# A change to a kernel

A Trainium2 kernel in raw Bass. Each change is traced through the code before it is run; then its result is given, and at the end why.

## The inputs

From the reference program:

~~~python
D_MODEL = 1024
BATCH = 1
SEQ = 256
DEPTH = 2
MEM_LEN = 256
DA_HEADS = 8
DA_HEAD_DIM = 64
DA_V_DIM = 2 * DA_HEAD_DIM
DA_WIDTH = DA_HEADS * DA_V_DIM
QK_WIDTH = DA_HEADS * 2 * DA_HEAD_DIM
LAMBDA_INIT_SCALE = 0.1
CONV_WIDTH = 512
CONV_K = 3
MEM_HEADS = 4
MEM_HEAD_DIM = 128
MEM_WIDTH = MEM_HEADS * MEM_HEAD_DIM
N_BRANCH = 3
ROPE_THETA = 10000.0
Q_BLOCK = 128
N_EXPERTS = 16
N_GROUPS = 4
EXPERTS_PER_GROUP = N_EXPERTS // N_GROUPS
TOP_K = 2
D_FF_EXPERT = 512
EXPERT_BLOCK = 128
LN_EPS = 1e-5
RMS_EPS = 1e-5
DEEPNORM_ALPHA = (2 * DEPTH) ** 0.25
DEEPNORM_BETA = (8 * DEPTH) ** -0.25
IN_SIZES = (QK_WIDTH, QK_WIDTH, DA_WIDTH, CONV_WIDTH, CONV_WIDTH, CONV_WIDTH, MEM_WIDTH, N_BRANCH * D_MODEL)
IN_COLS = sum(IN_SIZES)
IN_SPLITS = tuple(sum(IN_SIZES[:i + 1]) for i in range(len(IN_SIZES) - 1))
CTX_LEN = 256
GRID_W = 64
HEAD_DIM = 64
A_Q_HEADS = 6
A_KV_HEADS = 2
F_GROUPS = 4
F_GROUP_CH = 64
C_Q_HEADS = 6
C_KV_HEADS = 2
WINDOW = 128
NORM_EPS = 1e-6
def setup_inputs(seed=0):
    out = dict(first_inputs(seed))
    for name, value in second_inputs(seed + 1).items():
        if name != "x":
            out[name + "_2"] = value
    return out
def setup_inputs(seed=0):
    import zlib
    import numpy as np
    out = dict(_drawn_inputs(seed))
    spreads = {}
    factors = {'mem': 3.428,
     'lambda_q1': 8.0,
     'lambda_k1': 2.909,
     'lambda_q2': 6.58,
     'lambda_k2': 6.841,
     'diff_subln_g': 8.0,
     'w_mem_kv': 3.347,
     'w_br_mem': 3.481,
     'router_bias': 8.0,
     'b_ada_2': 3.621,
     'g_mix_2': 4.895,
     'q_norm_2': 8.0,
     'k_norm_2': 8.0,
     'sink_2': 8.0}
    for name, (base, spread) in spreads.items():
        noise = np.random.default_rng([zlib.crc32(name.encode()), seed]).standard_normal(out[name].shape)
        drawn = base * np.exp(spread * noise) if base else spread * noise
        out[name] = __import__('jax').numpy.asarray(drawn.astype(out[name].dtype))
    for name, factor in factors.items():
        out[name] = (out[name] * factor).astype(out[name].dtype)
    return out
~~~

## The kernel

This version passes the check below. Parts that the changes do not touch are left out, as marked.

~~~python
from contextlib import ExitStack, contextmanager
import math
import concourse.bass as bass
from concourse import mybir
ALU = mybir.AluOpType
ACT = mybir.ActivationFunctionType
F32 = mybir.dt.float32
I32 = mybir.dt.int32
AX_X = mybir.AxisListType.X
P = 128
D = 1024
DC = D // P
# ... lines 13 to 18 left out
CC = CONV // P
# ... lines 20 to 30 left out
KH = DC // 2
DOWN_PLACES = ((2, 0, 1, 5), (2, 1, 5, 0))
X_BANKS, CTX_TURN_BANKS = ((7, 0), (3, 2)), ((7, 6), (3, 2))
# ... lines 34 to 37 left out
LATE_SLOTS = [(2, 0, 1, 3, 4, 5)[i % 6] for i in range(3 + 2 + FU2 + 6)]
# ... lines 39 to 69 left out
class Counts:
# ... lines 71 to 78 left out
    def next(self, name, n=1):
        self.k[name] = self.k.get(name, 0) + n
        return self.value(name)
    @contextmanager
    def loop(self, eng, n, name):
        key = f"{self.engine} {name}"
        steps = LOOP_STEPS.get(key, {})
        before = dict(self.k)
        with eng.Fori(0, n) as i:
            self.loops.append((i, steps))
            yield i
            self.loops.pop()
# ... lines 91 to 96 left out
def build(nc, a, out):
    ctx = ExitStack()
    with ctx:
# ... lines 100 to 111 left out
        s_loaded = [sem(f"slot{i}_loaded") for i in range(RING)]
        s_free = sem("slots_free")
        s_full = {"act": sem("psum_full_for_act"), "dve": sem("psum_full_for_dve")}
# ... lines 115 to 156 left out
        s_first = sem("first_product_copied")
# ... lines 158 to 162 left out
        s_unit_read = sem("unit_products_read")
# ... lines 164 to 182 left out
        ring = sb("ring", [P, RING, TILE])
# ... lines 184 to 189 left out
        before = sb("before", [P, P])
# ... lines 191 to 221 left out
        def view(start, *shape):
# ... lines 223 to 228 left out
            elif len(shape) == 3:
# ... lines 230 to 285 left out
        late_rows = view(6144, TC, D)
# ... lines 287 to 308 left out
        down_rows = [ff[:, 4 * i:4 * i + 4, 0:T] for i in range(2 * TC)]
# ... lines 310 to 322 left out
        bank = [banks[:, i, :] for i in range(8)]
        block = ctx.enter_context(nc.Block())
        def lncol(which, l, c, n=1):
            return vecA[:, ds(16 * which + 8 * l + c, n)]
        def row_parts(ap):
            return ap.rearrange("p (q t) -> p q t", t=T)
# ... lines 329 to 331 left out
        def _(sp):
# ... lines 333 to 340 left out
            def tile(src, slot=None, start=0):
                s = at[0] % RING if slot is None else slot
# ... lines 343 to 346 left out
            for l in range(DEPTH):
# ... lines 348 to 381 left out
                if l == DEPTH - 1:
                    sp.wait_ge(s_ctx, 1)
                    for tc in range(TC):
                        sp.dma_start(XR[:, tc, :, T:2 * T], row_parts(a["ctx_2"][tc * P:tc * P + P, :])) \
# ... lines 386 to 422 left out
            late = list(LATE_SLOTS)
            for c in range(3):
                tile(a["w_in_2"][3 + c], late.pop(0))
            for c in range(2):
                tile(a["w_out_2"][2 + c], late.pop(0))
            for u in range(FU2):
                tile(a["w_ffn_2"][FU2 + u], late.pop(0))
            for b, (c0, kh) in enumerate(DOWN_BLOCKS):
                for half in range(2):
                    tile(a["w_down_late"][2 * b + half][:, 0:2 * kh * 512], late.pop(0))
# ... lines 433 to 473 left out
        def pairs2(l):
            us = []
            for kind in (0, 1):
                for hp in range(3):
                    for qb in range(TC):
                        us.append((kind, hp, qb, 0, 4))
                    if tokens2(l) > T:
                        for qb in range(TC, 2 * TC):
                            us.append((kind, hp, qb, TC, 2))
# ... lines 483 to 492 left out
        def _(pe):
# ... lines 494 to 498 left out
            def mm(out, weights, moving, start, stop, more=False):
                ins = nc.tensor.matmul(out, weights, moving, start=start, stop=stop)
                if unsent[0] and (more or not stop):
                    ins.then_inc(s_free, unsent[0])
                    unsent[0] = 0
                return ins
# ... lines 505 to 508 left out
            def free(b):
                if b in last:
                    pe.wait_ge(*last.pop(b))
# ... lines 512 to 527 left out
            def next_tile(slot=None):
                s = at[0] % RING if slot is None else slot
                at[0] += 1
                pe.wait_ge(s_loaded[s], C.next(f"loaded{s}", 16))
                return s
            def used(n=1):
                unsent[0] += n
            def slot(s, k, n):
                return ring[:, s, 0:k * n].rearrange("p (k n) -> p k n", k=k)
            def feature_product(w, chunk, src, nt, who, kc=DC, normed=False, turned=False):
                b = ring_bank(who)
                for k in range(kc):
                    if normed:
                        pe.wait_ge(s_norm, C.next("norm"))
                    if turned:
                        row_chunk(k)
# ... lines 544 to 554 left out
            def tile_features(src, nt, who, kc=DC, width=512, fresh=False):
                s = next_tile()
                for c in range(width // P):
                    if fresh and c == 0:
                        fresh_product(slot(s, kc, width))
                    else:
                        feature_product(slot(s, kc, width), c, src, nt, who, kc)
                used()
            def unit(src, sums, summed=0, between=None, last_but_one=None, kh=KH, width=512):
                if kh == KH:
                    wa, wb = (slot(next_tile(), DC, 512) for half in range(2))
                else:
                    w_ = slot(next_tile(), CC, D)
                    wa, wb = w_[:, :, 0:512], w_[:, :, 512:D]
                lo, hi, first, second = slice(0, kh), slice(kh, 2 * kh), slice(0, P), slice(P, T)
                n = C.next("unit_read", 6) - 6
                def product(b, rows, w):
                    free(b)
                    for c in range(0, 512, width):
                        for k in range(kh):
                            ins = mm(bank[b][:, c:c + width], rows[:, k, :], w[:, k, c:c + width],
                                     start=(k == 0), stop=(k == kh - 1), more=(c + width < 512))
                    return ins
# ... lines 578 to 582 left out
                product(0, src[:, lo, first], wa[:, lo, :]).then_inc(s_full["act"], 1)
                last[0] = (s_first, C.next("first"))
                handed(product(1, src[:, hi, first], wa[:, hi, :]), 1, 1)
# ... lines 586 to 589 left out
                handed(product(3, sums[:, 3 * kh:4 * kh, :], wb[:, hi, :]), 3, 4)
                tile_sum_ready()
                handed(product(5, sums[:, 0:kh, :], wa[:, lo, :]), 5, 5)
                tile_sum_ready()
                handed(product(2, sums[:, 2 * kh:3 * kh, :], wb[:, lo, :]), 2, 3)
                tile_sum_ready()
                handed(product(6, sums[:, 1 * kh:2 * kh, :], wb[:, hi, :]), 6, 2)
# ... lines 597 to 599 left out
                handed(product(4, src[:, hi, second], wa[:, hi, :]), 4, 6)
                used(2 if kh == KH else 1)
            def token_blocks(src):
                w = slot(next_tile(), CC, D)
# ... lines 604 to 677 left out
            def row_chunk(k):
# ... lines 679 to 682 left out
            def rows_turned(row, banks_):
                by_vector, by_act = banks_
                pe.wait_ge(s_late_rows_v, C.next("late_rows_v"))
                free(by_vector)
                for j in range(4):
                    ins = nc.tensor.transpose(bank[by_vector][:, j * P:j * P + P],
                                              row[:, 2 + j // 2, (j % 2) * P:(j % 2) * P + P], ident[:])
                ins.then_inc(s_full["dve"], 1)
                last[by_vector] = (s_late_norm_v, C.next("late_norm_v", KH))
                pe.wait_ge(s_late_rows_a, C.next("late_rows_a"))
                free(by_act)
                for j in range(4):
                    ins = nc.tensor.transpose(bank[by_act][:, j * P:j * P + P],
                                              row[:, j // 2, (j % 2) * P:(j % 2) * P + P], ident[:])
                ins.then_inc(s_full["act"], 1)
                last[by_act] = (s_late_norm_a, C.next("late_norm_a", KH))
            def expert_pair(pr, take, done):
# ... lines 700 to 709 left out
                for b, i in ((0, 0), (1, 2)):
                    free(b)
                    w = [slot(take(i + e), DC, FF1) for e in range(2)]
# ... lines 713 to 725 left out
                w = [slot(take(4 + e), FF1 // P, D) for e in range(2)]
# ... lines 727 to 742 left out
                pe.wait_ge(*last.pop(0))
                all_read()
            def expert_pairs():
                xg_copied, yex_copied = [], []
                def gather(pr):
# ... lines 748 to 755 left out
                    xg_copied.append((last[3], last[2]))
# ... lines 757 to 779 left out
                for pr in range(PAIRS):
# ... lines 781 to 784 left out
                    for b in (0, 1):
                        free(b)
                        w = [slot(next_tile(), DC, FF1) for e in range(2)]
# ... lines 788 to 811 left out
                    w = [slot(next_tile(), FF1 // P, D) for e in range(2)]
# ... lines 813 to 821 left out
                    yex_copied.append(last[6])
                def last_scatter():
                    scatter(PAIRS - 1)
                    pe.wait_ge(*last.pop(0))
                return more, last_scatter
            in2 = []
            def context_chunk(n):
                if n % 4 == 0:
                    in2.append(slot(next_tile(), DC, 512))
# ... lines 831 to 856 left out
            for half in range(2):
                pe.wait_ge(*x_copied[half])
                if half:
                    next_tile()
                for c, b in enumerate(FIRST_BANKS):
                    for k in range(4 * half, 4 * half + 4):
                        ins = mm(bank[b][:, 0:T], slot(0, DC, 512)[:, k, c * P:c * P + P], X[:, k, 0:T],
# ... lines 864 to 881 left out
            for l in range(DEPTH):
# ... lines 883 to 910 left out
                def partial_sums(t):
                    w = slot(next_tile(), DC, 512)
# ... lines 913 to 930 left out
                for s in range(len(UNITS1) + 3):
# ... lines 932 to 963 left out
                    if 0 <= s - 3 < len(UNITS1):
                        what, h, n = UNITS1[s - 3]
                        pe.wait_ge(*copied.pop(s - 3))
# ... lines 967 to 986 left out
                unit(oT, o_sums, summed=ROWS_SUMMED * l + 5, last_but_one=lambda: turned.append(turned_merged(0, 0)))
                w = []
                for tc in range(TC):
                    for t in range(2):
                        if tc == 0:
                            w.append(slot(next_tile(), DC, 512))
                        if tc == 0 and t == 1:
                            turned.append(turned_merged(1, 1))
                            turned.append(turned_merged(1, 0))
                        b = ring_bank("dve")
                        for k in range(DC):
                            if tc + t == 0 and k == 0:
                                pe.wait_ge(*turned[0])
                            if tc + t == 0 and k == 2:
                                turned.append(turned_merged(0, 1))
# ... lines 1002 to 1042 left out
                begun = (dict(C.k), dict(last), unsent[0])
# ... lines 1044 to 1047 left out
                with pe.Else():
                    C.k, unsent[0] = dict(begun[0]), begun[2]
                    last.clear()
                    last.update(begun[1])
# ... lines 1052 to 1080 left out
            def row_unit(weights, tokens, sums, kh, lo_ready=None, hi_ready=None, sums_ready=None, each_used=None,
                         after_second=None, after_fourth=None, after_fifth=None):
# ... lines 1083 to 1085 left out
                lo, hi = slice(0, kh), slice(kh, 2 * kh)
                n = C.next("unit_read", 6) - 6
                def product(b, rows, w, ready=None):
                    free(b)
                    for tc in range(TC):
                        for k in range(kh):
                            if ready and tc == 0:
                                ready(k)
                            ins = mm(bank[b][:, tc * T:tc * T + T], rows[:, k, tc * P:tc * P + P], w[:, k, :],
                                     start=(k == 0), stop=(k == kh - 1))
                    return ins
# ... lines 1097 to 1101 left out
                product(0, x_[:, lo, :], ll, lo_ready).then_inc(s_full["act"], 1)
                last[0] = (s_first, C.next("first"))
                handed(product(1, x_[:, hi, :], hl, hi_ready), 1, 1)
                if after_second:
                    after_second()
                if sums_ready:
                    sums_ready()
                handed(product(2, t4, hh), 2, 4)
# ... lines 1110 to 1112 left out
                handed(product(3, c_[:, lo, :], ll), 3, 3)
# ... lines 1114 to 1116 left out
                handed(product(4, t2, hh), 4, 2)
# ... lines 1118 to 1120 left out
                handed(product(5, t1, lh), 5, 5)
# ... lines 1122 to 1125 left out
                handed(product(6, c_[:, hi, :], hl), 6, 6)
                used()
            def mix_units(out_of, fourier_out):
# ... lines 1129 to 1134 left out
                    if k == 1:
                        pe.wait_ge(*out_of[1])
                for u in range(2):
                    w = slot(next_tile(3 + u), DC, 512)
                    quarters = (w[:, 0:KH, 0:T], w[:, KH:DC, 0:T], w[:, KH:DC, T:2 * T], w[:, 0:KH, T:2 * T])
                    row_unit(quarters, h2, (o_t1, o_t2, o_t4), KH, lo_ready=heads if u == 0 else None,
                             hi_ready=other_heads if u == 0 else None,
                             sums_ready=(lambda: pe.wait_ge(s_tsum, C.next("tsum"))) if u == 0 else None)
                for tc in range(TC):
                    rows_turned(mix_rows[tc], X_BANKS[tc])
            def down_units():
                for u, places in enumerate(DOWN_PLACES):
                    def quarter(s_):
                        start = down_late if s_ == 5 else 0
                        return ring[:, s_, start:start + FK2 * T].rearrange("p (k n) -> p k n", k=FK2)
                    def sums_ready():
                        next_tile(places[2])
                        next_tile(places[3])
                        if u == 0:
                            pe.wait_ge(s_tsum, C.next("tsum", FU2 - FU2 // 2))
                    def turned():
                        for tc in range(TC):
                            rows_turned(down_rows[tc], X_BANKS[tc])
                    if u == 0:
                        pe.wait_ge(s_ff_half, 2 * FU2 - 1)
                    next_tile(places[0])
                    row_unit([quarter(s_) for s_ in places], ff, (ff_t1, ff_t2, ff_t4), FK2,
                             hi_ready=lambda k: k == 0 and next_tile(places[1]), sums_ready=sums_ready, each_used=used,
                             after_second=(lambda: gain_row(down_diag[:, 0:8, :], (6, 7))) if u == 0 else None,
                             after_fourth=(lambda: gain_row(down_diag[:, 8:16, :], (6, 7))) if u == 0 else None,
                             after_fifth=turned if u else None)
# ... lines 1166 to 1172 stand in the diff
                            for k in range(KH):
                                if each and c == 0:
                                    each(k)
                                ins = mm(bank[b][:, c * T:c * T + T], weights[:, k, c * P:c * P + P], tokens[:, k, :],
                                         start=(k == 0), stop=(k == KH - 1))
# ... lines 1178 to 1190 stand in the diff
                        pe.wait_ge(s_tsum, C.next("tsum"))
                    full(gate_up(6, sum3, hc[:, 0:KH, :]), 6, "dve")
                    full(gate_up(4, w[:, 0:KH, 2 * P:4 * P], h_t1), 4, "dve")
                    if u:
                        full(gate_up(1, w[:, KH:DC, 0:2 * P], hx[:, KH:DC, :]), 1, "dve")
                    if u == 0:
                        pe.wait_ge(s_tsum, C.next("tsum"))
                    full(gate_up(3, w[:, KH:DC, 2 * P:4 * P], h_t4), 3, "dve")
                    pe.wait_ge(s_wsum, C.next("wsum"))
                    full(gate_up(2, sum4, hc[:, KH:DC, :]), 2, "dve")
                    used()
            def hidden_turned(u, tc):
                pe.wait_ge(s_late_hid, 2 * u + tc + 1)
                free(7)
                for j in range(LATE_UNITS[u][2]):
                    ins = nc.tensor.transpose(bank[7][:, j * P:j * P + P], late_hid[tc][:, j * P:j * P + P], ident[:])
# ... lines 1207 to 1213 stand in the diff
                    if begins:
                        free(b)
                    for k in range(kh):
                        if ready:
                            ready(k)
                        ins = mm(bank[b][:, 0:width], rows[:, k, :], w[:, k, :], start=(begins and k == 0),
                                 stop=(ends and k == kh - 1))
                    return ins
                def handed(ins, b, nth):
                    if ends:
                        ins.then_inc(s_full["dve"], 1)
# ... lines 1225 to 1232 stand in the diff
                    ins.then_inc(s_late_part, 1)
                if after_first:
                    after_first()
                handed(product(1, src[:, hi, first], wa[:, hi, :], hi_ready), 1, 1)
                if after_second:
                    after_second()
                pe.wait_ge(s_row_sums, summed)
                ins = product(3, sums[:, 3 * kh:4 * kh, :], wb[:, hi, :])
                handed(ins, 3, 3)
                if not ends:
                    ins.then_inc(s_late_part, 1)
                if after_third:
                    after_third()
                tile_sums(1)
                handed(product(5, sums[:, 0:kh, :], wa[:, lo, :]), 5, 5)
                tile_sums(2)
                handed(product(6, sums[:, kh:2 * kh, :], wb[:, hi, :]), 6, 2)
                handed(product(2, sums[:, 2 * kh:3 * kh, :], wb[:, lo, :]), 2, 4)
                tile_sums(1)
                handed(product(4, src[:, hi, second], wa[:, hi, :]), 4, 6)
            def late_tail(out_of, fourier_out):
                rows = h2[:, :, 0:T]
                def heads(k):
                    if k == 0:
                        pe.wait_ge(*out_of[0])
                    if k == 3:
                        pe.wait_ge(*fourier_out[0])
                def other_heads(k):
                    if k == 1:
                        pe.wait_ge(*out_of[1])
                wa, wb = (slot(next_tile(late.pop(0)), DC, 512) for half in range(2))
# ... lines 1264 to 1271 stand in the diff
                    else:
                        wb = ring[:, s, DC * width:2 * DC * width].rearrange("p (k n) -> p k n", k=DC)
# ... lines 1274 to 1283 stand in the diff
                    used(2 if width == 512 else 1)
                u = len(LATE_UNITS) - 1
                for b, (c0, kh) in enumerate(DOWN_BLOCKS):
                    wa, wb = (slot(next_tile(late.pop(0)), 2 * kh, 512) for half in range(2))
                    pe.wait_ge(s_late_ff, (4, 8, 12)[b])
                    late_unit(late_ff[:, c0:c0 + 2 * kh, :], ff_sums[b], wa, wb, kh, 512, ROWS_SUMMED * DEPTH + 3 + b, begins=(b == 0),
                              ends=(b == 2), after_first=(lambda: hidden_turned(u, 0)) if b == 0 else None,
                              after_second=(lambda: hidden_turned(u, 1)) if b == 0 else None)
                    used(2)
                release()
            late = list(LATE_SLOTS)
            for l in range(DEPTH):
                nt = tokens2(l)
                evicted = {}
                def turned_values(kind):
                    pe.wait_ge(*evicted[V_AT[kind]])
                    transposes([pj[:, V_AT[kind], k * P:k * P + P] for k in range(4)], ring_bank("act"), "act")
                for t in range(3):
                    w = slot(next_tile(late.pop(0)), DC, 512) if l else in2[t]
                    for c in range(4):
                        n = 4 * t + c
                        if l and n == 3:
                            for tc in range(TC):
                                rows_turned(down_rows[TC + tc], CTX_TURN_BANKS[tc])
                        feature_product(w, c, h2, proj_tokens(l, n) if l else T, "act", normed=(n + l == 0),
                                        turned=(l > 0 and n in (0, 3)))
                        evicted[n] = last[(turn["act"] - 1) % 2]
                        if l == DEPTH - 1 and n in (8, 9):
                            gain_row(gate_diag[n - 8], (0, 1))
                        if n == 4:
                            free(4)
                            for i in range(4):
# ... lines 1316 to 1355 left out
                for s in range(len(units) + 3):
# ... lines 1357 to 1379 left out
                    elif s == len(units):
# ... lines 1381 to 1395 left out
                    if 0 <= s - 3 < len(units):
                        kind, hp, qb, k0, n = units[s - 3]
                        b = HEADS_OUT[s % 2]
                        pe.wait_ge(*copied.pop(s - 3))
# ... lines 1400 to 1416 left out
        def _(act):
# ... lines 1418 to 1422 left out
            rows.append((stackA, 96, 8, a["g_final_2"].rearrange("(c p) -> c p", p=P)))
            rows.append((stackB, 0, 96, a["b_ada_2"].rearrange("l (c p) -> (l c) p", p=P)))
            rows.append((stackC, 0, 24, a["conv_w"].rearrange("l t (c p) -> (l t c) p", p=P)))
            rows.append((stackC, 24, 2, a["diff_subln_g"]))
            rows.append((stackC, 26, 8, a["c_2"].rearrange("a (c p) -> (a c) p", p=P)))
            rows.append((stackC, 34, 8, a["c_ctx_2"].rearrange("(c p) -> c p", p=P)))
# ... lines 1429 to 1476 left out
            def first_product():
                act.wait_ge(s_full["act"], C.next("full_act"))
                n = C.next("unit", 6)
                if n > 6:
                    act.wait_ge(s_unit_read, n - 10)
                nc.scalar.copy(unit_first, bank[0][:]).then_inc(s_first, 1)
# ... lines 1483 to 1545 left out
            for l in range(DEPTH):
# ... lines 1547 to 1559 left out
                first_product()
# ... lines 1561 to 1564 left out
                first_product()
                branch_gates()
                first_product()
                if l == 0:
                    first_product()
# ... lines 1570 to 1594 left out
                first_product()
# ... lines 1596 to 1598 left out
                first_product()
                branch_gates()
                first_product()
# ... lines 1602 to 1641 left out
                if l < DEPTH - 1:
                    first_product()
# ... lines 1644 to 1657 left out
            def row_first_copied(w=512):
                act.wait_ge(s_full["act"], C.next("full_act"))
                act.wait_ge(s_unit_read, C.next("unit", 6) - 10)
                nc.scalar.copy(first_p[:, 0:w], bank[0][:, 0:w]).then_inc(s_first, 1)
            def rows_normed(j, rows):
                act.wait_ge(s_late_rows, C.next("late_rows"))
                for tc in range(TC):
                    fn(rows[TC * j + tc], XR[:, tc, :, j * T:j * T + T], ACT.Square, accum_out=moments[:, tc, 0:1])
                act.drain()
                fn(rstd[:].unsqueeze(2), moments[:, :, 0:1], ACT.Sqrt, scale=1.0 / D,
                   bias=tiny[:, 62:63]).then_inc(s_late_root, 1)
                act.wait_ge(s_late_rstd, C.next("late_rstd"))
                for tc in range(TC):
                    fn(rows[TC * j + tc][:, 0:2, :], XR[:, tc, 0:2, j * T:j * T + T], ACT.Copy,
                       scale=rstd[:, tc:tc + 1]).then_inc(s_late_rows_a, 1)
            def row_chunks(j, banks_, l, shift):
                for tc in range(TC):
                    act.wait_ge(s_full["act"], C.next("full_act"))
                    b, t0 = banks_[tc][1], j * T + tc * P
                    for c in range(DC // 2):
                        fn(h2[:, c, t0:t0 + P], bank[b][:, c * P:c * P + P], ACT.Identity, scale=gmod[:, c, j:j + 1],
                           bias=ada[:, l, shift + c, j:j + 1]).then_inc(s_late_norm_a, 1)
            def seven_products():
                def first_copied():
                    act.wait_ge(s_full["act"], C.next("full_act"))
                    nc.scalar.copy(first_p, bank[0][:]).then_inc(s_first, 1)
# ... lines 1684 to 1686 left out
                rows_normed(0, mix_rows)
                row_chunks(0, X_BANKS, 0, 24)
                rows_normed(1, mix_rows)
                first_copied()
                row_chunks(1, CTX_TURN_BANKS, 0, 24)
# ... lines 1692 to 1713 left out
                rows_normed(0, down_rows)
                row_chunks(0, X_BANKS, 1, 0)
                rows_normed(1, down_rows)
            def late_tail():
                def row_root(tc):
                    act.wait_ge(s_late_rows, C.next("late_rows"))
                    fn(row_parts(late_rows[:, tc, :]), XR[:, tc, :, 0:T], ACT.Square, accum_out=moments[:, tc, 0:1])
# ... lines 1721 to 1723 left out
                def row_scaled(tc):
                    act.wait_ge(s_late_rstd, C.next("late_rstd"))
                    fn(row_parts(late_rows[:, tc, 0:512]), XR[:, tc, 0:2, 0:T], ACT.Copy,
# ... lines 1727 to 1732 left out
                def hidden_turned(u):
                    _, c0, n = LATE_UNITS[u]
                    for tc in range(TC):
                        act.wait_ge(s_full["act"], C.next("full_act"))
                        nc.scalar.copy(late_ff[:, c0:c0 + n, tc * P:tc * P + P],
                                       bank[7][:, 0:n * P].rearrange("p (k t) -> p k t", k=n)).then_inc(s_late_ff, 1)
# ... lines 1739 to 1749 left out
                for u, (width, _, _) in enumerate(LATE_UNITS):
                    if u:
                        row_first_copied(width)
                        hidden_turned(u - 1)
# ... lines 1754 to 1756 left out
                hidden_turned(len(LATE_UNITS) - 1)
# ... lines 1758 to 1774 left out
            for l in range(DEPTH):
# ... lines 1776 to 1787 left out
                for n in range(4):
                    if l and n == 3:
                        row_chunks(1, CTX_TURN_BANKS, l, 0)
# ... lines 1791 to 1841 left out
        def _(dve):
# ... lines 1843 to 1868 left out
            def row_sum(src, sums, i, kh=KH):
                lo, hi, first, second = slice(0, kh), slice(kh, 2 * kh), slice(0, P), slice(P, T)
                part_ = lambda i: sums[:, kh * i:kh * i + kh, :]
                a, b, op = ((src[:, lo, second], src[:, hi, second], ALU.add), (part_(0), src[:, lo, first], ALU.subtract),
                            (src[:, lo, first], src[:, lo, second], ALU.subtract),
                            (src[:, hi, first], part_(1), ALU.subtract))[i]
# ... lines 1875 to 1888 left out
            def unit(sa, dst, each=None, more=(), filler=(), kh=KH, second_filled=False):
# ... lines 1890 to 1894 left out
                dve.wait_ge(s_first, C.next("first"))
# ... lines 1896 to 1905 left out
                for do in filler:
# ... lines 1907 to 2044 left out
            for l in range(DEPTH):
                for dst, scale in ((qT, 0.125), (kT, 1.0)):
                    for h in range(HEADS):
                        if l == DEPTH - 1 and dst is qT and h == 4:
# ... lines 2049 to 2051 left out
                        if dst is qT and 1 <= h <= 4:
                            row_sum(X, x_sums1, h - 1)
                        if l == DEPTH - 1 and dst is qT and h == 6:
                            inverse(part[:, 0:T])
                        if l == DEPTH - 1 and dst is kT:
# ... lines 2057 to 2089 left out
                unit(UNIT_SLOTS[l][1], rows(gates), filler=(conv_summed,))
                dve.wait_ge(s_branch_gate, C.next("branch_gate", 2 * TC))
                unit(UNIT_SLOTS[l][2], rows(merged), each=conv_gated, filler=() if l else (lambda: memory_summed(0),), kh=CC // 2)
# ... lines 2093 to 2095 left out
                for s in range(len(UNITS1) + 3):
# ... lines 2097 to 2121 left out
                    if to_fold is not None:
# ... lines 2123 to 2162 left out
                unit(UNIT_SLOTS[l][4], rows(gates), more=(head_variances,),
                     filler=(lambda: head_norm(0), lambda: head_norm(1)))
# ... lines 2165 to 2171 left out
                unit(UNIT_SLOTS[l][5], rows(gates), filler=(heads_normed,))
# ... lines 2173 to 2264 left out
                begun = dict(C.k)
# ... lines 2266 to 2271 left out
                with dve.Else():
                    C.k = dict(begun)
# ... lines 2274 to 2291 left out
            def rms(nt, which, l, scale0, b=0):
                for c in range(DC):
                    if scale0 is not None:
# ... lines 2295 to 2297 left out
                for c in range(DC):
                    if scale0 is not None:
# ... lines 2300 to 2323 left out
            def modulation(l, which, scale0):
                for c in range(DC):
                    tsc(gmod[:, c, :], ada[:, l, scale0 + c, :], 1.0, lncol(which, l, c), ALU.add, ALU.mult)
            def row_gained(j, q, gains, y):
                drain()
                y2 = row_parts(y)
# ... lines 2330 to 2335 left out
            def rows_normed(j, rows):
                dve.wait_ge(s_late_root, C.next("late_root"))
                v.reciprocal(rstd[:], rstd[:])
                drain().then_inc(s_late_rstd, 1)
                for tc in range(TC):
                    tsc(rows[TC * j + tc][:, 2:4, :], XR[:, tc, 2:4, j * T:j * T + T], rstd[:, tc:tc + 1], None,
                        ALU.mult).then_inc(s_late_rows_v, 1)
            def row_chunks(j, banks_, l, shift):
                for tc in range(TC):
                    filled()
                    b, t0 = banks_[tc][0], j * T + tc * P
                    for c in range(DC // 2, DC):
                        tsc(h2[:, c, t0:t0 + P], bank[b][:, (c - 4) * P:(c - 3) * P], gmod[:, c, j:j + 1],
                            ada[:, l, shift + c, j:j + 1], ALU.mult, ALU.add).then_inc(s_late_norm_v, 1)
                C.next("late_norm_a", DC)
            def row_unit(u, weights, gains, loaded=None, gains_ready=(None, None), filler=None, x_done=None,
                         x_normed=None, c_done=None, x_turned=None):
                ll, hl, hh, lh = weights
                y = ctx_gate
                dve.wait_ge(s_first, C.next("first"))
                if loaded:
                    loaded()
                tt(ll, ll, lh, ALU.subtract)
                drain().then_inc(s_tile_sums, 1)
                tt(lh, lh, hh, ALU.add)
                drain().then_inc(s_tile_sums, 1)
                filled()
                tt(y, first_p, bank[1][:], ALU.add).then_inc(s_unit_read, 1)
                if gains_ready[0]:
                    gains_ready[0]()
                row_gained(0, 2 * u, gains[0], y)
                filled()
                tt(hh, hh, ll, ALU.subtract)
                drain().then_inc(s_tile_sums, 1)
                tt(hl, hl, hh, ALU.subtract)
                drain().then_inc(s_tile_sums, 1)
                if filler:
                    filler()
                filled()
                filled()
                tt(u_two, first_p, bank[4][:], ALU.add).then_inc(s_unit_read, 1)
                drain()
                tt(u_three, u_two, bank[3][:], ALU.add).then_inc(s_unit_read, 1)
                drain()
                tt(y, u_three, bank[2][:], ALU.add).then_inc(s_unit_read, 1)
# ... lines 2381 to 2395 stand in the diff
                if c_done:
                    drain().then_inc(s_late_rows, 1)
            def mix_units():
                x_, c_ = h2[:, :, 0:T], h2[:, :, T:2 * T]
                drain()
                tt(o_t1, c_[:, 0:KH, :], x_[:, 0:KH, :], ALU.subtract)
                drain()
                tt(o_t2, c_[:, KH:DC, :], o_t1, ALU.subtract)
                tt(c_[:, 0:KH, :], c_[:, KH:DC, :], c_[:, 0:KH, :], ALU.subtract)
                drain()
                tt(o_t4, x_[:, KH:DC, :], o_t2, ALU.subtract)
                drain().then_inc(s_tsum, 1)
                def early():
                    first_sums()
                    modulation(0, 5, 32)
                for u in range(2):
                    w = ring[:, 3 + u, :].rearrange("p (k n) -> p k n", k=DC)
                    quarters = (w[:, 0:KH, 0:T], w[:, KH:DC, 0:T], w[:, KH:DC, T:2 * T], w[:, 0:KH, T:2 * T])
                    row_unit(u, quarters, gain_rows, filler=None if u else early, x_done=u, c_done=u,
                             x_normed=(lambda: rows_normed(0, mix_rows)) if u else None)
                row_chunks(0, X_BANKS, 0, 24)
                rows_normed(1, mix_rows)
                filled()
                row_chunks(1, CTX_TURN_BANKS, 0, 24)
            def down_units():
                counts = {s_: before2 // RING + 1 + (FU2 + 2 - s_) // 3 if s_ < 3 else before2 // RING for s_ in (0, 1, 2, 5)}
                for u, places in enumerate(DOWN_PLACES):
                    for s_ in places:
                        counts[s_] += 1
                    needed = [(s_, 16 * counts[s_]) for s_ in places[2:]]
                    weights = []
                    for s_ in places:
                        start = down_late if s_ == 5 else 0
                        weights.append(ring[:, s_, start:start + FK2 * T].rearrange("p (k n) -> p k n", k=FK2))
# ... lines 2430 to 2442 stand in the diff
                hx, hc = h2[:, :, 0:T], h2[:, :, T:2 * T]
                fx, fc = ff[:, :, 0:T], ff[:, :, T:2 * T]
                pair = lambda b: bank[b][:].rearrange("p (c t) -> p c t", c=2)
                wide = lambda ap: ap.rearrange("p (c t) -> p c t", c=2)
                dve.wait_ge(s_free, RING + before2)
                for k in range(KH):
                    dve.wait_ge(s_late_norm_a, C.value("late_norm_a") - KH + k + 1)
                    drain()
                    tt(h_t1[:, k, :], hc[:, k, :], hx[:, k, :], ALU.subtract)
                    drain()
                    tt(h_t2[:, k, :], hc[:, k + KH, :], h_t1[:, k, :], ALU.subtract)
                    drain().then_inc(s_tsum, 1)
                tt(hc[:, 0:KH, :], hc[:, KH:DC, :], hc[:, 0:KH, :], ALU.subtract)
                drain().then_inc(s_tsum, 1)
                tt(h_t4, hx[:, KH:DC, :], h_t2, ALU.subtract)
                drain().then_inc(s_tsum, 1)
                for u in range(FU2):
                    c = 2 * u
                    dve.wait_ge(s_first, C.next("first"))
                    filled()
                    done(tt(u_two, first_p, bank[5][:], ALU.add))
                    drain()
                    filled()
                    done(tt(u_three, u_two, bank[6][:], ALU.add))
                    drain()
                    if u < FU2 - 1:
                        w = held(u + 1)
                        sums_but_last(w, unit_sums)
                    filled()
                    tt(fc[:, c:c + 2, :], wide(u_three), pair(4), ALU.add)
                    done(tt(u_two, u_two, bank[4][:], ALU.add))
# ... lines 2474 to 2506 left out
            def late_tail():
# ... lines 2508 to 2515 left out
                def late_unit(tiles, w, outs, second_filled=False, summed=None):
                    f, two, three, x_ = (ap[:, 0:w] for ap in (first_p, late_two, late_three, late_x))
                    product = lambda b: bank[b][:, 0:w]
                    dve.wait_ge(s_first, C.next("first"))
# ... lines 2520 to 2522 left out
                    outs(0, 0, f, product(1), add)
# ... lines 2524 to 2531 left out
                    tt(two, f, product(6), add).then_inc(s_unit_read, 1)
                    drain()
                    tt(x_, two, product(5), add)
                    drain()
                    outs(0, 1, x_, product(3), add)
                    filled()
                    tt(three, two, product(2), add).then_inc(s_unit_read, 1)
                    drain()
                    outs(1, 1, three, product(5), add)
                    filled()
                    outs(1, 0, three, product(4), sub)
                def gained(gains, tc, half, y):
# ... lines 2544 to 2547 left out
                    tt(x_, x_, row_parts(y), add)
# ... lines 2549 to 2552 left out
                def row_scaled(tc):
                    row_inverse(tc)
                    drain().then_inc(s_late_rstd, 1)
                    tsc(row_parts(late_rows[:, tc, 512:D]), x_part(tc, 1), rstd[:, tc:tc + 1], None, mult) \
# ... lines 2557 to 2570 left out
                tiles_of = lambda n: [ring[:, s_, n * i:n * i + n] for s_ in (slots.pop(0), slots.pop(0)) for i in range(2)]
# ... lines 2572 to 2591 left out
                for u, (w, _, _) in enumerate(LATE_UNITS):
# ... lines 2593 to 2617 left out
                    else:
                        s_ = slots.pop(0)
# ... lines 2620 to 2631 left out
                def ended(tc, half, a_, b_, op):
                    if (tc, half) == (1, 0):
# ... lines 2634 to 2636 left out
                        tt(x_part(1, 0), x_part(1, 0), row_parts(y), sub)
# ... lines 2638 to 2644 left out
                    if (tc, half) == (1, 1):
                        tt(late_three, late_three, part(gain_rows[1], 0), mult)
                        drain()
                        tt(x_part(1, 0), x_part(1, 0), row_parts(late_three), add)
# ... lines 2649 to 2651 left out
                for tc in range(TC):
                    row_inverse(tc)
                    stt(row_parts(out_tok[:, tc, :]), XR[:, tc, :, 0:T], rstd[:, tc:tc + 1], row_parts(final_gain),
# ... lines 2655 to 2660 left out
            for l in range(DEPTH):
                nt = tokens2(l)
                if l == 0:
                    rms(T, 4, 0, 8, 4)
                    drain()
                    for tc in range(TC):
                        tt(XR[:, tc, :, 0:T], row_parts(rows_gained[:, tc, :]), row_parts(ln_bias), ALU.add)
# ... lines 2668 to 2768 left out
def _down_quarters(np, w):
    tiles = []
    for u in range(2):
        for k0, n0 in ((0, 0), (FK2, 0), (FK2, T), (0, T)):
            q = w[k0:k0 + FK2, :, 512 * u + n0:512 * u + n0 + T]
            tiles.append(q.transpose(1, 0, 2).reshape(P, FK2 * T))
    return np.stack(tiles)
def _by_tile(np, name, w):
# ... lines 2777 to 2783 left out
    rows = k // P
    tiles = []
    for m in w:
        for c in range(0, n, width):
            for k0 in range(0, k // P, rows):
                t = m[k0:k0 + rows, :, c:c + width].transpose(1, 0, 2).reshape(P, -1)
                tiles.append(np.pad(t, ((0, 0), (0, rows * width - t.shape[1]))))
# ... lines 2791 to 2799 left out
def _down_blocks(np, down):
    rows = down.reshape(FC2, P, D).transpose(1, 0, 2)
    tiles = []
    for c0, kh in DOWN_BLOCKS:
        for half in range(2):
            t = rows[:, c0:c0 + 2 * kh, 512 * half:512 * half + 512].reshape(P, -1)
            tiles.append(np.pad(t, ((0, 0), (0, TILE - t.shape[1]))))
    return np.stack(tiles)
def kernel(**inputs):
# ... lines 2809 to 2815 left out
    inputs["w_ffn_2"] = _gates_and_ups(np, np.asarray(inputs.pop("w_gate_2")), np.asarray(inputs.pop("w_up_2")))
# ... lines 2817 to 2827 left out
~~~

## The check

Each version is built for the chip and then run in the instruction-level simulator with its race detector on. The run must end, and the outputs must be finite and agree with the reference within bounds. A version can fail by a data race, a semaphore race, a deadlock, NaN or inf, wrong values, a read of memory that it has not written, or a refusal by the build. The simulator fills memory that was never written with NaN and refuses most reads of bytes that still belong to an earlier tile.

## Change 1, to the kernel above

~~~diff
--- before.py
+++ after.py
@@ -1166,7 +1166,8 @@
             def seven_products():
                 hx, hc = h2[:, :, 0:T], h2[:, :, T:2 * T]
                 for u in range(FU2):
-                    w = slot(next_tile(u % 3), DC, 4 * P)
+                    if u != 1:
+                        w = slot(next_tile(u % 3), DC, 4 * P)
                     def gate_up(b, weights, tokens, each=None):
                         free(b)
                         for c in range(2):
@@ -1178,13 +1179,20 @@
                         return ins
                     sum2, sum3, sum4 = unit_sums if u else first_unit_sums
                     summed = (lambda: (s_tsum, C.next("tsum"))) if u == 0 else None
-                    gate_up(0, w[:, 0:KH, 0:2 * P], hx[:, 0:KH, :], row_chunk if u == 0 else None) \
-                        .then_inc(s_full["act"], 1)
-                    last[0] = (s_first, C.next("first"))
+                    def first_product(w_):
+                        gate_up(0, w_[:, 0:KH, 0:2 * P], hx[:, 0:KH, :], row_chunk if u == 0 and w_ is w else None) \
+                            .then_inc(s_full["act"], 1)
+                        last[0] = (s_first, C.next("first"))
+                    if u == 1:
+                        w = w_next
+                    else:
+                        first_product(w)
                     if u == 0:
                         full(gate_up(1, w[:, KH:DC, 0:2 * P], hx[:, KH:DC, :], lambda k: row_chunk(KH + k)), 1, "dve")
                         for tc in range(TC):
                             rows_turned(mix_rows[TC + tc], CTX_TURN_BANKS[tc])
+                        w_next = slot(next_tile(1), DC, 4 * P)
+                        first_product(w_next)
                     pe.wait_ge(s_wsum, C.next("wsum"))
                     full(gate_up(5, sum2, h_t2, (lambda k: pe.wait_ge(*summed())) if u == 0 else None), 5, "dve")
                     if u == 0:
@@ -1207,7 +1215,8 @@
                 ins.then_inc(s_full["act"], 1)
                 last[7] = (s_late_ff, 2 * u + tc + 1)
             def late_unit(src, sums, wa, wb, kh, width, summed, begins=True, ends=True,
-                          lo_ready=None, hi_ready=None, after_first=None, after_second=None, after_third=None):
+                          lo_ready=None, hi_ready=None, after_first=None, after_second=None, after_third=None,
+                          begun=False):
                 lo, hi, first, second = slice(0, kh), slice(kh, 2 * kh), slice(0, P), slice(P, T)
                 n = C.next("unit_read", 6) - 6 if ends else 0
                 def product(b, rows, w, ready=None):
@@ -1225,8 +1234,11 @@
                         last[b] = (s_unit_read, n + nth)
                 def tile_sums(count):
                     pe.wait_ge(s_tile_sums, C.next("tile_sums", count))
-                ins = product(0, src[:, lo, first], wa[:, lo, :], lo_ready)
-                if ends:
+                if not begun:
+                    ins = product(0, src[:, lo, first], wa[:, lo, :], lo_ready)
+                if begun:
+                    pass
+                elif ends:
                     ins.then_inc(s_full["act"], 1)
                     last[0] = (s_first, C.next("first"))
                 else:
@@ -1264,8 +1276,18 @@
                 late_unit(rows, late_sums, wa, wb, KH, 512, ROWS_SUMMED * DEPTH + 1, lo_ready=heads, hi_ready=other_heads)
                 used(2)
                 rows_turned(row_parts(late_rows[:, 0, :]), (7, 6))
+                s_next = []
+                def second_unit_begun():
+                    rows_turned(row_parts(late_rows[:, 1, :]), (7, 6))
+                    s_next.append(next_tile(late.pop(1)))
+                    free(0)
+                    for k in range(KH):
+                        ins = mm(bank[0][:], rows[:, k, 0:P], slot(s_next[0], DC, 512)[:, k, :],
+                                 start=(k == 0), stop=(k == KH - 1))
+                    ins.then_inc(s_full["act"], 1)
+                    last[0] = (s_first, C.next("first"))
                 for u, (width, c0, nc_) in enumerate(LATE_UNITS):
-                    s = next_tile(late.pop(0))
+                    s = s_next[0] if u == 1 else next_tile(late.pop(0))
                     wa = ring[:, s, 0:DC * width].rearrange("p (k n) -> p k n", k=DC)
                     if width == 512:
                         wb = slot(next_tile(late.pop(0)), DC, 512)
@@ -1274,10 +1296,10 @@
                     if u == 0:
                         late_unit(rows, late_sums, wa, wb, KH, width, ROWS_SUMMED * DEPTH + 2,
                                   lo_ready=row_chunk, hi_ready=lambda k: row_chunk(KH + k),
-                                  after_second=lambda: rows_turned(row_parts(late_rows[:, 1, :]), (7, 6)))
+                                  after_second=second_unit_begun)
                     elif width == 512:
                         late_unit(rows, late_sums, wa, wb, KH, width, ROWS_SUMMED * DEPTH + 2, after_first=lambda: hidden_turned(u - 1, 0),
-                                  after_second=lambda: hidden_turned(u - 1, 1))
+                                  after_second=lambda: hidden_turned(u - 1, 1), begun=(u == 1))
                     else:
                         late_unit(rows, late_sums, wa, wb, KH, width, ROWS_SUMMED * DEPTH + 2, after_second=lambda: hidden_turned(u - 1, 0),
                                   after_third=lambda: hidden_turned(u - 1, 1))
@@ -2381,15 +2403,19 @@
                 row_gained(0, 2 * u + 1, gains[0], y)
                 if x_done:
                     drain().then_inc(s_late_rows, 1)
+                if x_normed and x_turned:
+                    x_normed()
                 filled()
                 tt(y, u_three, bank[5][:], ALU.add)
                 if gains_ready[1]:
                     gains_ready[1]()
                 row_gained(1, 2 * u + 1, gains[1], y)
+                if x_normed and not x_turned:
+                    x_normed()
                 tt(u_two, u_two, bank[5][:], ALU.add).then_inc(s_unit_read, 1)
                 drain()
-                if x_normed:
-                    x_normed()
+                if x_turned:
+                    x_turned()
                 filled()
                 tt(u_two, u_two, bank[6][:], ALU.add).then_inc(s_unit_read, 1)
                 row_gained(1, 2 * u, gains[1], u_two)
@@ -2430,13 +2456,11 @@
                     def loaded():
                         for s_, n in needed:
                             dve.wait_ge(s_loaded[s_], n)
-                    def x_normed():
-                        rows_normed(0, down_rows)
-                        row_chunks(0, X_BANKS, 1, 0)
                     row_unit(u, weights, gain_rows, loaded=loaded, x_done=u, c_done=u,
                              gains_ready=(None, None) if u else (lambda: dve.wait_ge(s_gain_rows, 1),
                                                                 lambda: dve.wait_ge(s_gain_rows, 2)),
-                             filler=None if u else (lambda: modulation(1, 4, 8)), x_normed=x_normed if u else None)
+                             filler=None if u else (lambda: modulation(1, 4, 8)), x_normed=(lambda: rows_normed(0, down_rows)) if u else None,
+                             x_turned=(lambda: row_chunks(0, X_BANKS, 1, 0)) if u else None)
                 rows_normed(1, down_rows)
                 row_chunks(1, CTX_TURN_BANKS, 1, 0)
             def seven_products():
~~~

### Trace

1. The hunks, in the diff's order.
 - PE `seven_products`: the slot-1 tile is taken and product 0 of u=1 is issued (bank 0, `s_full["act"]`, `s_first`) inside u=0, after the context transposes. u=1 reuses `w_next`.
 - `late_unit`: gains `begun`, which skips product 0 and its increment.
 - PE `late_tail`: `second_unit_begun` transposes row 1 (banks 7, 6), takes a tile by `late.pop(1)` and issues a product 0 in bank 0. Unit u=1 takes `s = s_next[0]` and passes `begun`.
 - DVE `row_unit`: `x_normed` moves earlier and `x_turned` appears.
 - DVE `down_units`: its old `x_normed` is split into those two.

2. `seven_products`, order of the Act increments. For u=0, PE increments `s_full["act"]` for product 0, for two context transposes, and now for product 0 of u=1. Before, the fourth was the same product, since every product between goes through `full(..., "dve")`. The printed Act lines consume `first_copied()` and then `row_chunks(1, CTX_TURN_BANKS, ...)`, two waits. Counts and order agree.

3. Bank 0 and operands of the early product. `free(0)` waits on `last[0] = (s_first, ...)`, the copy of u=0. Act makes that copy after `rows_normed(1, mix_rows)`, which the transposes already needed, so no cycle forms. `hx[:, 0:KH]` is complete because all eight `row_chunk` calls have passed. `w_ is w` is false for `w_next`, so `row_chunk` is not called twice.

4. Does Act overwrite `first_p` too early for u=1? The guard stands in left-out Act lines. In the old order PE waited only for `s_first` before this product, and its `s_wsum` wait precedes product 2, so PE did not hold back a copy until DVE's late reads. The change removes no printed wait that protected `first_p`. Nothing against it is shown.

5. `unsent`. The mix unit's `used()` still leaves on the first matmul of u=0, and DVE's `wait_ge(s_free, RING + before2)` is still met. The free for u=0's tile now leaves on u=1's product 5, after `s_wsum`. That sum needs slot 1, which PE has already seen loaded, and not a refill of slot 0. No printed line makes a cycle.

6. `late_tail`, slots by hand. `LATE_SLOTS` cycles (2,0,1,3,4,5). Indices 0-2 go to the in tiles (2,0,1) and 3-4 to the out tiles (3,4). Index 5 is slot 5, index 6 slot 2, index 7 slot 0 and index 8 slot 1. Suppose unit 0 has width 512. It runs `next_tile(late.pop(0))` for slot 5, then `wb = slot(next_tile(late.pop(0)), DC, 512)` for slot 2, both before `late_unit` is called. When `after_second` runs, `late` begins [0, 1, ...]. Then `late.pop(1)` returns slot 1, the second tile of unit 1.

7. Could that be intended, through another width? With unit 0 narrow, only one entry is popped before, and `late[0], late[1]` are still unit 1's pair. With unit 1 narrow, `late[1]` would belong to unit 2 and `begun` would not be passed. In no case is entry 1 the first tile of unit 1. SP loads in order with `late.pop(0)`, and DVE's printed accesses take `slots.pop(0)`.

8. Consequence at u=1. `wa` is slot 1, and `wb = slot(next_tile(late.pop(0)), DC, 512)` is slot 0. Call the first-loaded tile A (slot 0) and the second B (slot 1). The host fills `w_ffn_2` in order, so A and B hold different weights. PE treats B as `wa` and A as `wb`, while DVE still treats A as the first. The products are no longer those that DVE's sums combine.

9. Do the two engines also collide? PE's order is: product 0 on `wa.lo`, 1 on `wa.hi`, 3 on `wb.hi`, `tile_sums(1)`, 5 on `wa.lo`, `tile_sums(2)`, then 6 on `wb.hi` and 2 on `wb.lo`, `tile_sums(1)`, and 4 on `wa.hi`. DVE's in-place sums for the late unit are left out. The same scheme is printed in `row_unit`: `tt(ll, ll, lh, ALU.subtract)`, increment, `tt(lh, lh, hh, ALU.add)`, increment, then hh and hl. PE's waits match that sequence: `wa.lo` is changed by sum 1, `wb.lo` and `wb.hi` by sums 2 and 3, and `wa.hi` by sum 4.

10. With the swap, product 5 after `tile_sums(1)` reads B.lo. DVE writes B.lo in sum 2 or 3, directly behind sum 1 in the printed analogue, and PE does not wait for those sums before product 5. The Trainium skill's architecture page says that engines run in parallel and are ordered only by semaphores. The read and the write are unordered: a race on SBUF.

11. A second form. The early product 0 waits only for `s_loaded[1]`. `s_first` then tells DVE nothing about slot 0, whose tile it alters first. Whether DVE waits for that slot itself is left out, so this stays open.

12. The rest of that hunk. `free(0)` waits for u=0's copy. Act's `row_first_copied` waits on `s_unit_read` before overwriting `first_p`. Act's order (row 1 transpose, first product, hidden transposes) matches PE's. `begun` skips exactly one increment and one `C.next("first")`, both done early. Only the slot is wrong.

13. DVE `row_unit`. In `down_units` u=1, PE signals 5, then two vector transposes, then 6. DVE consumes `filled()` for 5, two in `row_chunks`, then 6. `rows_normed` now runs before product 5 is known to be finished and writes `down_rows`, the x part of `ff`. Act's `Square` already wrote all of those rows right after `s_late_rows`, which is sent before that `filled()`, so no new bytes are exposed. Products 0 and 1, the x readers, were consumed earlier. XR is drained before the increment.

14. In `mix_units`, `x_normed` precedes the `u_two` add instead of following it. It waits only for Act's root, which needs the `s_late_rows` already sent. This closes too.

15. Weighing. `late.pop(1)` swaps unit 1's tiles for PE only, on every schedule. Wrong values would follow, but the unordered read of a tile that DVE rewrites in place is met first, during unit 1, and the detector should report it before outputs are compared. The forecast is a data race on the ring slot, with wrong values as the runner-up.

Verdict before the run: it fails with a data race (chance of passing: 4 in 100).

### Result

The version failed with a data race.

~~~text
RaceCondition: Single-core race (core 0)
WRITE(ring) without proper synchronization with prior op READ(ring) which is PE instruction #5032, but this WRITE is only synchronized with PE instructions through #5023.
Prior Instruction I-7759 :  PE Matmult wait:S[unit_products_read]>=119 out=[dt.float32@banks_set+2560:[[4096, 128], [1, 512]]] in=[dt.float32@ring_set+4096:[[24576, 128], [1, 512]], dt.float32@arena_set+4096:[[18432, 128], [1, 128]]] start_tensor_calc=True stop_tensor_calc=False tile_size=(128, 128) tile_position=(0, 0) 
Current Instruction I-13499 : DVE TensorTensor out=[dt.float32@ring_set+4096:[[24576, 128], [1, 2048]]] in=[dt.float32@ring_set+6144:[[24576, 128], [1, 2048]], dt.float32@ring_set+4096:[[24576, 128], [1, 2048]]] op=AluOpType.subtract 
~~~

## Trying a fix

Steps 6 to 10 found this. `ring_set+4096` is slot 1's low half; `banks_set+2560` is bank 5. PE #5032 begins product 5; DVE's subtract is synchronized only through PE #5023. `late.pop(1)` must become `late.pop(0)`, restoring A, B order.

~~~diff
--- before.py
+++ after.py
@@ -1280,5 +1280,5 @@
                 def second_unit_begun():
                     rows_turned(row_parts(late_rows[:, 1, :]), (7, 6))
-                    s_next.append(next_tile(late.pop(1)))
+                    s_next.append(next_tile(late.pop(0)))
                     free(0)
                     for k in range(KH):
~~~

Unit 1 takes slot 0 early and slot 1 at its own start, so product 5 reads A.lo after `tile_sums(1)`. The new risk is that the early `s_first` no longer implies slot 1 is loaded. PE #5023 is likely product 1's last matmul, which follows that load wait, so DVE's write to B should stay ordered. Left-out DVE lines and values never yet compared leave some doubt; a pass is likely. Chance of passing: 88 in 100.

The patched version failed with a data race.

~~~text
RaceCondition: Single-core race (core 0)
READ(ring) without proper synchronization with prior op WRITE(ring) that updates slot1_loaded to 592, but this READ only waited on slot1_loaded >= 576. The prior op is SDMA packets on HWDGE queue of SP (qSPDynamicHW) engines 0,1,2,3,4,5,6,7,8,9,10,11,12,13,14,15 (#208 on engine 0).
Prior Instruction I-583 :  SP DMACopy wait:S[slots_free]>=201 out=[dt.float32@ring_set+4096:[[24576, 128], [1, 4096]]] in=[dt.float32@in_w_ffn_2_set+7340032:[[4096, 128], [1, 4096]]] queue=qSPDynamicHW mode=Copy oob_is_err=True cce_op=AluOpType.bypass single_packet=False ant_dge_precooked=True  update:S[slot1_loaded]+=16
[cut]
~~~

### A second try, on top of the first

The swap's race is gone; a fault it hid shows, and the first forecast judged it wrongly. SP's DMA I-583 writes slot 1 (B), raising `slot1_loaded` to 592; the READ waited only for 576. The reader is cut. PE reads B after its own load wait, so the reader is likely DVE's first tile sum in left-out lines: the analogue `tt(ll, ll, lh, ALU.subtract)` reads `lh` right after `s_first`. Before the change PE took both tiles before product 0, so `s_first` implied both loads. `second_unit_begun` takes only A. `pop(1)` supplied B's wait by accident. A repair must put both load waits, in order, before the early product. DVE's count for each slot is left out, so PE is the place. In `seven_products`, one tile holds all quarters.

~~~diff
--- before.py
+++ after.py
@@ -1280,5 +1280,5 @@
                 def second_unit_begun():
                     rows_turned(row_parts(late_rows[:, 1, :]), (7, 6))
-                    s_next.append(next_tile(late.pop(0)))
+                    s_next.extend([next_tile(late.pop(0)) for half in range(2)])
                     free(0)
                     for k in range(KH):
@@ -1291,5 +1291,5 @@
                     wa = ring[:, s, 0:DC * width].rearrange("p (k n) -> p k n", k=DC)
                     if width == 512:
-                        wb = slot(next_tile(late.pop(0)), DC, 512)
+                        wb = slot(s_next[1] if u == 1 else next_tile(late.pop(0)), DC, 512)
                     else:
                         wb = ring[:, s, DC * width:2 * DC * width].rearrange("p (k n) -> p k n", k=DC)
~~~

The early product again follows both load waits, so `s_first` covers slots 0 and 1, and PE keeps A as `wa` and B as `wb`. Each tile is still counted once. The new risk is a deadlock on B's load, but no `used()` lies between this point and unit 1's old start, and the swapped version already waited for slot 1 here and went on. A value error hidden until now is the remaining doubt. Chance of passing: 92 in 100.

The patched version passed the check.

The run confirms slot order and load waits together; the patched version was not run on a chip. It cures both faults. The early product stays, but now waits for B too. That DVE's first tile sum was the reader is a guess at left-out lines. "A repair must put both load waits": a DVE wait, as `loaded` in `down_units`, could serve. "no `used()` lies between": unit 0's does, unsent until a later matmul. The other hunks were not tested alone.

## Why change 1 failed

The deciding rule comes from the code: both engines must give a tile the same role. The Trainium skill's architecture page says that engines order only through semaphores. A chip would be harmed: the race is real, and the swapped weights give wrong products even without it (not run).

The second fault has its own rule: of another engine's loads on a hardware queue (here SP's), a semaphore passes on only what follows from the waits that its sender, and whoever the sender waited for, had each made before signalling. Before the change, each wide unit of PE waited for both loads ahead of product 0, and Act's `s_first` carried both to DVE. The early product cut B's load out of that chain.

The swapped version likely kept A's load covered for DVE through B's. The Trainium skill's DMA page says that an increment lands only after every earlier write from that DMA engine, and A is loaded before B on the same queue. In the right order A's full count says nothing of B, which is loaded later.

The trace in hindsight. The forecast was right, by the right cause. Steps 6 to 10 decided it and hold. Step 6 supposed that unit 0 has width 512, since `LATE_UNITS` is left out; the first message and the passing patch agree with it. Step 9 took DVE's sums from the analogue `row_unit`; the first message confirms a write of the `wb` lo half.

Step 12's "Only the slot is wrong" does not hold: with the slot mended, a load wait was still missing. Step 11 had the right kind of doubt, that `s_first` no longer covers the unit's other tile. It asked about slot 0 under the swap, and its "tells DVE nothing about slot 0" is likely false, since slot 1's full count covers the earlier load of slot 0. In the mended order the tile left uncovered was slot 1's. The code that step 4 doubted over `first_p` and the reordered `rows_normed` of steps 13 and 14 are unchanged in the patched version, and the check found no fault in them.

To carry over. When a product is issued ahead of its unit and takes tiles from a shared list, run the list by hand up to the call and compare the slot and its role (`wa` or `wb`) with what the other engine that rewrites those tiles assumes. Then list the load waits that used to stand before that product's signal, and keep each one that the other engine relies on, or give that engine a wait of its own.
